# Start-up of the mixer's first chunk: split first weight units, wider transpose banks, constant loads moved to another queue, SBUF layout phase

A Trainium2 kernel in raw Bass, reviewed for correctness before it was run.

## The reference

~~~python
import jax, jax.numpy as jnp
from jax import lax
import numpy as np
D_MODEL = 1024
BATCH = 1
SEQ = 2048
DEPTH = 1
D_MIX = D_MODEL
D_POOL = D_MIX // 2
POOL_WINDOWS = (2, 4, 8, 16)
N_POOL_GROUPS = len(POOL_WINDOWS)
POOL_GROUP = D_POOL // N_POOL_GROUPS
D_CONV = D_MIX - D_POOL
CONV_WIDTH = 3
D_PROJ = D_POOL + 3 * D_CONV
N_EXPERTS = 16
N_EXPERT_GROUPS = 4
EXPERTS_PER_GROUP = N_EXPERTS // N_EXPERT_GROUPS
TOP_K = 2
D_EXPERT = D_MODEL // 2
EXPERT_BLOCK = 128
ALPHA = float((2 * DEPTH) ** 0.25)
BETA = float((8 * DEPTH) ** -0.25)
LN_EPS = 1e-5
kernel_name = "hybrid_pool_conv_grouped_moe_deepnorm"
def layer_norm(x, g, b):
    xf = x.astype(jnp.float32)
    mu = jnp.mean(xf, axis=-1, keepdims=True)
    xc = xf - mu
    var = jnp.mean(xc * xc, axis=-1, keepdims=True)
    return (xc * lax.rsqrt(var + LN_EPS) * g + b).astype(x.dtype)
def causal_multiscale_pool(v, pool_w, pool_scale):
    bsz, s, _ = v.shape
    vf = v.astype(jnp.float32)
    csum = jnp.cumsum(vf, axis=1)
    n_avail = jnp.arange(1, s + 1, dtype=jnp.float32)
    outs = []
    for g, win in enumerate(POOL_WINDOWS):
        sl = slice(g * POOL_GROUP, (g + 1) * POOL_GROUP)
        cg = csum[..., sl]
        prev = jnp.pad(cg, ((0, 0), (win, 0), (0, 0)))[:, :s]
        mean = (cg - prev) / jnp.minimum(n_avail, float(win))[None, :, None]
        outs.append(mean - vf[..., sl])
    pooled = jnp.stack(outs, axis=2).astype(v.dtype)
    mixed = jnp.einsum("bsgc,gcd->bsgd", pooled, pool_w).reshape(bsz, s, D_POOL)
    return mixed * pool_scale
def gated_short_conv(gate_b, gate_c, u, conv_w, conv_b):
    z = gate_c * u
    y = lax.conv_general_dilated(
        z, conv_w[:, None, :], window_strides=(1,), padding=[(CONV_WIDTH - 1, 0)],
        dimension_numbers=("NWC", "WIO", "NWC"), feature_group_count=D_CONV)
    return gate_b * (y + conv_b)
def hybrid_mixer(h, w_in, pool_w, pool_scale, conv_w, conv_b, w_out):
    proj = h @ w_in
    v = proj[..., :D_POOL]
    gb = proj[..., D_POOL:D_POOL + D_CONV]
    gc = proj[..., D_POOL + D_CONV:D_POOL + 2 * D_CONV]
    u = proj[..., D_POOL + 2 * D_CONV:]
    pool_out = causal_multiscale_pool(v, pool_w, pool_scale)
    conv_out = gated_short_conv(gb, gc, u, conv_w, conv_b)
    return jnp.concatenate([pool_out, conv_out], axis=-1) @ w_out
def grouped_moe(x, w_router, router_bias, w1, w3, w2):
    t, d = x.shape
    probs = jax.nn.softmax((x @ w_router).astype(jnp.float32), axis=-1)
    sel = probs + router_bias.astype(jnp.float32)
    grp_score = lax.top_k(sel.reshape(t, N_EXPERT_GROUPS, EXPERTS_PER_GROUP), 2)[0].sum(-1)
    gidx = jnp.argmax(grp_score, axis=-1)
    gmask = jnp.arange(N_EXPERT_GROUPS)[None, :] == gidx[:, None]
    emask = jnp.repeat(gmask, EXPERTS_PER_GROUP, axis=1)
    _, eidx = lax.top_k(jnp.where(emask, sel, -jnp.inf), TOP_K)
    gate = jnp.take_along_axis(probs, eidx, axis=-1)
    gate = gate / jnp.sum(gate, axis=-1, keepdims=True)
    m = t * TOP_K
    flat_e = eidx.reshape(m).astype(jnp.int32)
    flat_tok = jnp.arange(m, dtype=jnp.int32) // TOP_K
    order = jnp.argsort(flat_e, stable=True)
    e_sorted = flat_e[order]
    counts = jnp.bincount(flat_e, length=N_EXPERTS)
    starts = jnp.cumsum(counts) - counts
    padded = ((counts + EXPERT_BLOCK - 1) // EXPERT_BLOCK) * EXPERT_BLOCK
    pend = jnp.cumsum(padded)
    pstarts = pend - padded
    rank = jnp.arange(m, dtype=jnp.int32) - starts[e_sorted]
    dest_sorted = (pstarts[e_sorted] + rank).astype(jnp.int32)
    dest = jnp.zeros((m,), jnp.int32).at[order].set(dest_sorted)
    n_rows = ((m + EXPERT_BLOCK - 1) // EXPERT_BLOCK + N_EXPERTS) * EXPERT_BLOCK
    n_blocks = n_rows // EXPERT_BLOCK
    xbuf = jnp.zeros((n_rows, d), x.dtype).at[dest].set(x[flat_tok])
    blk_start = jnp.arange(n_blocks, dtype=jnp.int32) * EXPERT_BLOCK
    blk_e = jnp.minimum(jnp.searchsorted(pend, blk_start, side="right"), N_EXPERTS - 1)
    def expert_block(args):
        xb, e = args
        hid = jax.nn.silu(xb @ w1[e]) * (xb @ w3[e])
        return hid @ w2[e]
    ybuf = lax.map(expert_block, (xbuf.reshape(n_blocks, EXPERT_BLOCK, d), blk_e))
    ybuf = ybuf.reshape(n_rows, d)
    y = ybuf[dest].reshape(t, TOP_K, d) * gate[..., None].astype(x.dtype)
    return jnp.sum(y, axis=1)
def setup_inputs(seed: int = 0) -> dict:
    key = jax.random.key(seed)
    ks = jax.random.split(key, 20)
    f32 = jnp.float32
    nrm = lambda k, shape: jax.random.normal(k, shape, f32)
    return {
        "x": nrm(ks[0], (BATCH, SEQ, D_MODEL)),
        "ln_in_g": 1.0 + 0.02 * nrm(ks[1], (D_MODEL,)),
        "ln_in_b": 0.02 * nrm(ks[2], (D_MODEL,)),
        "w_in": nrm(ks[3], (DEPTH, D_MODEL, D_PROJ)) * D_MODEL ** -0.5,
        "pool_w": nrm(ks[4], (DEPTH, N_POOL_GROUPS, POOL_GROUP, POOL_GROUP)) * POOL_GROUP ** -0.5,
        "pool_scale": 1.0 + 0.1 * nrm(ks[5], (DEPTH, D_POOL)),
        "conv_w": nrm(ks[6], (DEPTH, CONV_WIDTH, D_CONV)) * CONV_WIDTH ** -0.5,
        "conv_b": 0.02 * nrm(ks[7], (DEPTH, D_CONV)),
        "w_out": nrm(ks[8], (DEPTH, D_MIX, D_MODEL)) * (D_MIX ** -0.5 * BETA),
        "ln1_g": 1.0 + 0.02 * nrm(ks[9], (DEPTH, D_MODEL)),
        "ln1_b": 0.02 * nrm(ks[10], (DEPTH, D_MODEL)),
        "w_router": nrm(ks[11], (D_MODEL, N_EXPERTS)) * D_MODEL ** -0.5,
        "router_bias": 0.01 * nrm(ks[12], (N_EXPERTS,)),
        "exp_w1": nrm(ks[13], (DEPTH, N_EXPERTS, D_MODEL, D_EXPERT)) * D_MODEL ** -0.5,
        "exp_w3": nrm(ks[14], (DEPTH, N_EXPERTS, D_MODEL, D_EXPERT)) * D_MODEL ** -0.5,
        "exp_w2": nrm(ks[15], (DEPTH, N_EXPERTS, D_EXPERT, D_MODEL)) * (D_EXPERT ** -0.5 * BETA),
        "ln2_g": 1.0 + 0.02 * nrm(ks[16], (DEPTH, D_MODEL)),
        "ln2_b": 0.02 * nrm(ks[17], (DEPTH, D_MODEL)),
    }
def reference(x, ln_in_g, ln_in_b, w_in, pool_w, pool_scale, conv_w, conv_b, w_out,
              ln1_g, ln1_b, w_router, router_bias, exp_w1, exp_w3, exp_w2, ln2_g, ln2_b):
    bsz, s, d = x.shape
    h = layer_norm(x, ln_in_g, ln_in_b)
    for l in range(DEPTH):
        mix = hybrid_mixer(h, w_in[l], pool_w[l], pool_scale[l], conv_w[l], conv_b[l], w_out[l])
        h = layer_norm(ALPHA * h + mix, ln1_g[l], ln1_b[l])
        ffn = grouped_moe(h.reshape(bsz * s, d), w_router, router_bias,
                          exp_w1[l], exp_w3[l], exp_w2[l]).reshape(bsz, s, d)
        h = layer_norm(ALPHA * h + ffn, ln2_g[l], ln2_b[l])
    return h
_drawn_inputs = setup_inputs
def setup_inputs(seed=0):
    import zlib
    import numpy as np
    out = dict(_drawn_inputs(seed))
    spreads = {}
    factors = {}
    for name, (base, spread) in spreads.items():
        noise = np.random.default_rng([zlib.crc32(name.encode()), seed]).standard_normal(out[name].shape)
        drawn = base * np.exp(spread * noise) if base else spread * noise
        out[name] = __import__('jax').numpy.asarray(drawn.astype(out[name].dtype))
    for name, factor in factors.items():
        out[name] = (out[name] * factor).astype(out[name].dtype)
    return out
~~~

## The kernel before

This version passed the check below.

Parts that the change does not touch are left out, as marked.

~~~python
from contextlib import ExitStack
import numpy as np
import concourse.bass as bass
import concourse.mybir as mybir
F32 = mybir.dt.float32
F32R = mybir.dt.float32r
I32 = mybir.dt.int32
U32 = mybir.dt.uint32
ACT = mybir.ActivationFunctionType
ALU = mybir.AluOpType
AX = mybir.AxisListType
P = 128
SEQ = 2048
D = 1024
KT = D // P
CHUNK = 512
NCH = SEQ // CHUNK
TPC = CHUNK // P
NT = SEQ // P
WINDOWS = (2, 4, 8, 16)
NG = len(WINDOWS)
HIST = 16
CONV_W = 3
NE = 16
NEG = 4
EPG = NE // NEG
DE = 512
FT = DE // P
ALPHA = float(2.0 ** 0.25)
EPS = 1e-5
UNIT = 2048
RING = 8
RING1 = 4
CU = 12
EU = 6
MU = NCH * CU
NB = 48
NBP = NB + 1
HOT_T = NT // 2
LAST = 4096.0
BIG = 1.0e30
DVE_PER_CHUNK = 62
ALIGN = 128
class Chain:
    def __init__(self, eng, sem):
        self.eng, self.sem, self.n, self.turn, self.per = eng, sem, 0, None, 0
    def mark(self, ins):
        ins.then_inc(self.sem, 1)
        self.n += 1
        return self.n if self.turn is None else self.turn * self.per + self.n
    def need(self, value):
        self.eng.wait_ge(self.sem, value)
    def link(self, ins):
# ... lines 54 to 61 left out
def build(nc, x, ln_in_g, ln_in_b, w_in, pool_w, pool_scale, conv_w, conv_b, w_out, ln1_g, ln1_b,
          w_router, router_bias, exp_w1, exp_w3, exp_w2, ln2_g, ln2_b, out):
    h0_dram = nc.dram_tensor("h0_scratch", (SEQ, D), F32).ap()
    h1_dram = nc.dram_tensor("h1_scratch", (SEQ, D), F32).ap()
    sum_dram = nc.dram_tensor("sum_scratch", (SEQ, D), F32).ap()
    x_rows, out_rows = x[0], out[0]
    w_in_v = w_in[0].rearrange("(k p) (s g c) -> p k s g c", p=P, s=4, g=NG)
    w_out_v = w_out[0].rearrange("(a b r p) (n c) -> p b n a r c", p=P, a=2, b=2, n=2)
    w1_v = exp_w1[0].rearrange("(g i) (k p) f -> i g p k f", p=P, g=NEG)
    w3_v = exp_w3[0].rearrange("(g i) (k p) f -> i g p k f", p=P, g=NEG)
    w2_v = exp_w2[0].rearrange("(g i) (k p) n -> i g p k n", p=P, g=NEG)
    with ExitStack() as ctx:
        def sb(name, shape, dt=F32):
            return ctx.enter_context(nc.sbuf_tensor(name, shape, dt))
        def sem(name):
            return ctx.enter_context(nc.semaphore(name))
        def aligned(name):
            gap = -((nc.sbuf_base + 31) // 32 * 32) % ALIGN
            if gap:
                sb(name, [P, gap // 4])
        ring_hi = sb("ring_hi", [P, RING, UNIT], F32R)
        ring_hi_end = nc.sbuf_base
        ring_lo = sb("ring_lo", [P, RING, UNIT], F32R)
        ring_lo_end = nc.sbuf_base
        stage = sb("stage", [P, 2, UNIT])
        ident = sb("ident", [P, P])
        gate = sb("gate", [P, NBP])
        token = sb("token", [P, NBP], U32)
        gat_now = sb("gat_now", [P, 1], U32)
        sum_now = sb("sum_now", [P, 1], U32)
        put_now = sb("put_now", [P, 1], U32)
        out_now = sb("out_now", [P, 1], U32)
        table = sb("table", [P, 2, NBP], I32)
        nblocks = sb("nblocks", [P, 3], I32)
        half = sb("half", [P, 1])
        ARENA = 15488
        aligned("arena_pad")
        arena = sb("arena", [P, ARENA])
        arena_at = nc.sbuf_base - 4 * ARENA
        LOW = ARENA - (EU - 2) * UNIT
        class Place:
            def __init__(self, at=arena_at, end=arena_at + 4 * LOW):
                self.at, self.end = at, end
            def __call__(self, name, shape, dt=F32):
                size = 4 * int(np.prod(shape[1:]))
                step = ALIGN if size >= 512 else 32
# ... lines 108 to 117 left out
        wr = m("wr", [P, KT, NE])
        stats = m("stats", [P, 2, 6])
        mv = m("mv", [P, 2])
        vareps = m("vareps", [P, 1])
        rstd = m("rstd", [P, 1])
        assert m.at <= arena_at + 4 * (LOW + UNIT)
        g_in = m("g_in", [P, D])
        b_in = m("b_in", [P, D])
        hrow = m("hrow", [P, 2, D])
        vext = m("vext", [P, HIST + CHUNK])
        sum_a = m("sum_a", [P, HIST + CHUNK])
        sum_b = m("sum_b", [P, HIST + CHUNK])
        zext = m("zext", [P, CONV_W - 1 + CHUNK])
        cacc = m("cacc", [P, CHUNK])
        pw_hi = m("pw_hi", [P, NG, P], F32R)
        pw_lo = m("pw_lo", [P, NG, P], F32R)
        vhist = m("vhist", [P, NG, HIST])
        zhist = m("zhist", [P, NG, CONV_W - 1])
        edge = m("edge", [P, NG, HIST])
        cw = m("cw", [P, CONV_W, NG])
        cb = m("cb", [P, NG])
        ps = m("ps", [P, NG])
        pw_raw = h1t[:, 0:NG, :]
        r = Place(ring_hi_end - 4 * 2 * UNIT, ring_hi_end)
        NTE = [P, NT, NE]
# ... lines 143 to 211 left out
        e = Place(ring_hi_end - 4 * (RING - EU) * UNIT, ring_hi_end)
        g_2 = e("g_2", [P, D])
        b_2 = e("b_2", [P, D])
        rrow = e("rrow", [P, D])
        nrow = e("nrow", [P, D])
        acc = [ctx.enter_context(nc.psum_tensor(f"acc{i}", [P, 512], F32)) for i in range(4)]
        aux = ctx.enter_context(nc.psum_tensor("aux", [P, 512], F32))
        tp = [ctx.enter_context(nc.psum_tensor(f"tp{i}", [P, 4, P], F32)) for i in range(2)]
        logits = ctx.enter_context(nc.psum_tensor("logits", [P, 512], F32))
        last_banks = [tp, [a[:].rearrange("p (q t) -> p q t", t=P) for a in acc[0:2]]]
        ht_v = [a[:, RING1:RING1 + 2, :].rearrange("p u (k t) -> p (u k) t", t=CHUNK) for a in (ring_hi, ring_lo)]
        mix_v = [a[:, RING1 + 2:RING, :].rearrange("p u (k t) -> p (u k) t", t=CHUNK) for a in (ring_hi, ring_lo)]
        s_gin = sem("ln_in_loaded")
        s_const = sem("const_loaded")
        s_cset = sem("const_set")
        s_pw = sem("pool_w_split")
        s_stage = [sem(f"stage{j}_in") for j in range(EU)]
        s_hi = sem("unit_hi")
        s_lo = sem("unit_lo")
# ... lines 231 to 308 left out
        block = ctx.enter_context(nc.Block())
        def bc(ap, n=P):
            return ap.rearrange("(a d) -> a d", a=1).to_broadcast([n, ap.shape[0]])
        N_CONST = 7
        @block.sync
        def _(sp):
# ... lines 315 to 325 left out
            def x_first(t):
                sp.dma_start(hres[:, t, :], x_rows[t * P:(t + 1) * P, :]).then_inc(s_x0[t], 16)
            x_first(0)
            sp.dma_start(g_in[:], bc(ln_in_g)).then_inc(s_gin, 16)
            sp.dma_start(b_in[:], bc(ln_in_b)).then_inc(s_gin, 16)
            x_first(1)
            for j in range(CU):
                if j >= 2:
                    sp.wait_ge(s_lo, j - 1)
                load_mixer(j)
                if j < 2:
                    x_first(j + 2)
            with sp.Fori(1, NCH) as c:
                for j in range(CU):
                    sp.wait_ge(s_lo, c * CU + j - 1)
                    load_mixer(j)
            def load_expert(ex, j):
# ... lines 343 to 347 left out
            for j in (0, 1, 4, 2, 3, 5):
                if j < 2:
                    sp.wait_ge(s_lo, MU - 1 + j)
                elif j == 4:
                    sp.wait_ge(s_mix, 2 * NCH * NG)
# ... lines 353 to 359 left out
                    load_expert(ex, j)
        @block.tensor
        def _(pe):
            def three(dst, w_hi, w_lo, x_hi, x_lo, start, stop):
                nc.tensor.matmul(dst, w_hi, x_hi, start=start, stop=False)
                nc.tensor.matmul(dst, w_hi, x_lo, start=False, stop=False)
                return nc.tensor.matmul(dst, w_lo, x_hi, start=False, stop=stop)
            def unit_cols(slot, lo, n):
                return [a[:, slot, lo:lo + n] for a in (ring_hi, ring_lo)]
            def section(slot, which, bank):
                for k in range(KT):
                    w = unit_cols(slot, (2 * k + which) * P, P)
                    mm = three(acc[bank][:], *w, ht_v[0][:, k, :], ht_v[1][:, k, :], k == 0, k == KT - 1)
                return mm
            def transpose_tile(rows, sem_out):
                for b in range(2):
                    for q in range(4):
                        k = 4 * b + q
                        mm = nc.tensor.transpose(tp[b][:, q, :], rows[:, k * P:(k + 1) * P], ident[:])
                    mm.then_inc(sem_out, 1)
            def tr_tile(c, t):
                pe.wait_ge(s_h, c * TPC + t + 1)
                if not (isinstance(c, int) and c == 0 and t == 0):
                    pe.wait_ge(s_trlo, (c * TPC + t) * 2)
                if t == 0 and not (isinstance(c, int) and c <= 1):
                    pe.wait_ge(s_h1tc, (c - 1) * TPC * 2)
                transpose_tile(hres[:, t, :] if isinstance(c, int) and c == 0 else hrow[:, t % 2, :], s_tr)
            def pool_map(c, g):
                if isinstance(c, int) and c == 0 and g == 0:
                    pe.wait_ge(s_pw, 2)
                    pe.wait_ge(s_const, 16 * N_CONST)
                pe.wait_ge(s_polo, c * NG + g + 1)
                if not (isinstance(c, int) and c == 0 and g == 0):
                    pe.wait_ge(s_mix, (c * NG + g) * 2)
                three(aux[:], pw_hi[:, g, :], pw_lo[:, g, :], mix_v[0][:, g, :], mix_v[1][:, g, :], True, True)\
                    .then_inc(s_pm, 1)
# ... lines 396 to 400 left out
            def route_tile(c, t):
                pe.wait_ge(s_h1tc, (c * TPC + t + 1) * 2)
                tile = (c * TPC + t)
                dst = logits[:, bass.ds(tile * NE, NE)]
                for k in range(KT):
                    mm = nc.tensor.matmul(dst, h1t[:, k, :], wr[:, k, :], start=(k == 0), stop=(k == KT - 1))
                mm.then_inc(s_log, 1)
            LAST = NCH - 1
            def chunk(c, first, last):
                for j in range(8):
                    g = j // 2
                    pe.wait_ge(s_lo, c * CU + j + 1)
                    if j == 0:
                        pe.wait_ge(s_trlo, (c + 1) * TPC * 2)
                    slot = j % RING1
                    for which in range(2):
                        sct = (j % 2) * 2 + which
                        if g == 0 and not first:
                            pe.wait_ge(s_res, c * 2 * TPC - TPC + sct + 1)
                        if g > 0:
                            pe.wait_ge(s_free[sct], c * NG + g)
                        section(slot, which, sct).then_inc(s_sec[sct], 1)
                    if j % 2 == 0 and g > 0:
                        pool_map(c, g - 1)
# ... lines 425 to 429 left out
                def half(j, t, n, b):
# ... lines 431 to 436 left out
                    if b == 1:
                        mm.then_inc(s_out, 1)
                    return mm
                for j in range(8, 10 if last else CU):
# ... lines 441 to 445 left out
                    if j == 9:
                        pe.wait_ge(s_mix, (c * NG + 4) * 2)
                    pe.wait_ge(s_lo, c * CU + j + 1)
                    for t in range(TPC):
                        if j == 8:
# ... lines 451 to 456 left out
                    if b == 0:
                        mm.then_inc(s_used, 1)
                    if not last and j < CU - 1:
                        tr_tile(c + 1, j - 7)
                if last:
                    pe.wait_ge(s_lo, c * CU + CU)
                    for t in range(TPC):
                        pe.wait_ge(s_res, c * 2 * TPC + t + 1)
                        half(10, t, 1, 0)
                        half(11, t, 1, 1)
            pe.wait_ge(s_cset, 1)
            for t in range(TPC):
                tr_tile(0, t)
            chunk(0, True, False)
            with pe.Fori(1, NCH - 1) as c:
                chunk(c, False, False)
            chunk(LAST, False, True)
            def h1_last(t):
                pe.wait_ge(s_h1, LAST * TPC + t + 1)
                if t < 2:
                    pe.wait_ge(s_res, NCH * 2 * TPC)
                else:
                    pe.wait_ge(s_h1tc, (LAST * TPC + t - 1) * 2)
                for b in range(2):
                    for q in range(4):
                        k = 4 * b + q
                        mm = nc.tensor.transpose(last_banks[t % 2][b][:, q, :], hres[:, t, k * P:(k + 1) * P], ident[:])
                    mm.then_inc(s_h1t, 1)
            def route_last(t):
                pe.wait_ge(s_h1tc, (LAST * TPC + t + 1) * 2)
                tile = LAST * TPC + t
                for k in range(KT):
                    mm = nc.tensor.matmul(logits[:, tile * NE:(tile + 1) * NE], (h1t, h1t_b)[t % 2][:, k, :], wr[:, k, :],
                                          start=(k == 0), stop=(k == KT - 1))
                mm.then_inc(s_log, 1)
            h1_last(0)
            for t in range(TPC):
# ... lines 494 to 499 left out
            nc.tensor.matmul(acc[0][:, 0:256], upper[:], flat, start=True, stop=True)
            nc.tensor.matmul(acc[1][:, 0:256], ones[:], flat, start=True, stop=True).then_inc(s_pre, 1)
            for k in range(2):
                for t in range(NT):
                    if t % HOT_T == 0:
                        pe.wait_ge(s_hot, 2 * k + t // HOT_T + 1)
                    mm = nc.tensor.matmul(acc[2][:, 0:2 * NBP], hot_r[:, k, t, :],
                                          hot_b[:, k, t].rearrange("p v b -> p (v b)"),
                                          start=k == 0 and t == 0, stop=k == 1 and t == NT - 1)
            mm.then_inc(s_lst, 1)
            def x_tile(b):
                pe.wait_ge(s_gat, b * 16 + 16)
                if not (isinstance(b, int) and b == 0):
                    pe.wait_ge(s_xtlo, b * 2)
                transpose_tile(xg[:], s_xt)
            def up(e_of, which, used):
                for h in range(2):
                    pe.wait_ge(s_elo[which], e_of * 2 + h + 1)
                    for q in range(4):
                        k = 4 * h + q
                        xs = unit_cols(2 * which + h, q * 512, 512)
                        mm = three(acc[which][:], xt_hi[:, k, :], xt_lo[:, k, :], *xs,
                                   k == 0, k == KT - 1)
                mm.then_inc(used, 1)
            def down(e_of):
                for h in range(2):
                    pe.wait_ge(s_elo[2], e_of * 2 + h + 1)
                    for q in range(2):
                        k = 2 * h + q
                        for n in range(2):
                            xs = unit_cols(4 + h, q * 1024 + n * 512, 512)
                            mm = three(acc[2 + n][:], ht_hi[:, k, :], ht_lo[:, k, :], *xs,
                                       k == 0, k == FT - 1)
                mm.then_inc(s_w2, 1)
            def hid_tile(b):
                pe.wait_ge(s_hid, b + 1)
                if not (isinstance(b, int) and b == 0):
                    pe.wait_ge(s_htlo, b)
                for q in range(FT):
                    mm = nc.tensor.transpose(aux[:, q * P:(q + 1) * P], hid[:, q * P:(q + 1) * P], ident[:])
                mm.then_inc(s_htr, 1)
            pe.wait_ge(s_tab, 1)
            nb = pe.value_load(nblocks[0:1, 0:1], min_val=NE, max_val=NB)
# ... lines 543 to 566 left out
        def _(act):
            def split_hi(slot_in, landed, slot):
                act.wait_ge(s_stage[slot_in], landed)
                nc.scalar.copy(ring_hi[:, slot:slot + 1, :], staged(slot_in)).then_inc(s_hi, 1)
            def split_hi_expert(ex, j):
                act.wait_ge(s_stage[j], (ex + 1) * 16 + (MU // 2 * 32 if j < 2 else 0))
                nc.scalar.copy(ring_hi[:, j:j + 1, :], staged(j)).then_inc(s_ehi[j // 2], 1)
            def unit_ahead(c, j, last):
                ja = j + RING1 - 1
# ... lines 576 to 579 left out
                if not (isinstance(c, int) and c == 0 and j == 0):
                    if j == 0:
                        act.wait_ge(s_out, c * 2 * TPC)
                    elif j < 9:
                        q = (j - 1) // 2
                        act.wait_ge(s_sec[3 if (j - 1) % 2 else 1], c * NG + q + 1)
                    elif j == 10:
                        act.wait_ge(s_out, c * 2 * TPC + TPC)
                    else:
                        act.wait_ge(s_used, c * 2 + (1 if j == 9 else 2))
                split_hi(slot_in, landed, ja % RING1)
            def tr_hi(c, t):
                for b in range(2):
                    act.wait_ge(s_tr, (c * TPC + t) * 2 + b + 1)
                    nc.scalar.copy(ht_v[0][:, 4 * b:4 * b + 4, t * P:(t + 1) * P], tp[b][:]).then_inc(s_trhi, 1)
            def pool_mix_hi(c, g):
                act.wait_ge(s_pm, c * NG + g + 1)
                nc.scalar.activation(mix_v[0][:, g, :], aux[:], ACT.Copy, scale=ps[:, g:g + 1]).then_inc(s_pmhi, 1)
            def conv_mix_hi(c, g):
                act.wait_ge(s_cv, c * NG + g + 1)
                nc.scalar.copy(mix_v[0][:, NG + g, :], cacc[:]).then_inc(s_cvhi, 1)
            def h1t_copy(c, t):
                for b in range(2):
                    act.wait_ge(s_h1t, (c * TPC + t) * 2 + b + 1)
                    nc.scalar.copy(h1t[:, 4 * b:4 * b + 4, :], tp[b][:]).then_inc(s_h1tc, 1)
            def alpha_h1(c, t):
                act.wait_ge(s_h1out[t], c * 16 + 16)
                act.wait_ge(s_h1t, (c * TPC + t + 1) * 2)
                nc.scalar.mul(hres[:, t, :], hres[:, t, :], ALPHA).then_inc(s_ah, 1)
                act.wait_ge(s_ah, c * TPC + t + 1)
                act.dma_start(sum_dram[bass.ds((c * TPC + t) * P, P), :], hres[:, t, :]).then_inc(s_ahout[t], 16)
            def res_load(c, t):
                act.wait_ge(s_ahout[t], c * 16)
                act.wait_ge(s_h0out[t], c * 16)
                act.dma_start(hres[:, t, :], h0_dram[bass.ds((c * TPC + t) * P, P), :]).then_inc(s_hres[t], 16)
            def chunk(c, first, last):
                for j in range(CU):
                    if j == 9:
                        pool_mix_hi(c, 3)
                    unit_ahead(c, j, last)
                    g = j // 2
                    if not first and 3 <= j < 7:
                        h1t_copy(c - 1, j - 3)
                    if not first and 4 <= j < 8:
                        alpha_h1(c - 1, j - 4)
                    if not first and 5 <= j < 9:
                        res_load(c, j - 5)
                    if j < 8 and j % 2 == 0:
                        if g > 0:
                            conv_mix_hi(c, g - 1)
                        if not (first and g == 0):
                            act.wait_ge(s_cv, c * NG + g)
                        act.wait_ge(s_sec[1], c * NG + g + 1)
                        nc.scalar.copy(zext[:, 2:], acc[1][:]).then_inc(s_free[1], 1)
                    if j < 8 and j % 2 == 1:
                        if g > 0:
# ... lines 636 to 639 left out
                        nc.scalar.activation(cacc[:], zext[:, 2:], ACT.Identity, scale=cw[:, 2, g:g + 1],
                                             bias=cb[:, g:g + 1]).then_inc(s_zt, 1)
                        act.wait_ge(s_sec[2], c * NG + g + 1)
                        if not (first and g == 0):
                            act.wait_ge(s_pool, c * NG + g)
                        nc.scalar.copy(vext[:, HIST:], acc[2][:]).then_inc(s_free[2], 1)
                        act.wait_ge(s_pool, c * NG + g + 1)
                        nc.scalar.copy(mix_v[0][:, g, :], sum_a[:, HIST:]).then_inc(s_pohi, 1)
                    if last and j == 9:
                        act.wait_ge(s_used, c * 2 + 1)
                        split_hi_expert(0, 0)
                    if last and j == 10:
                        act.wait_ge(s_out, c * 2 * TPC + TPC)
                        split_hi_expert(0, 1)
                        act.wait_ge(s_sec[3], NCH * NG)
                        split_hi_expert(0, 4)
                    if j == 8:
                        conv_mix_hi(c, 3)
                        if not last:
                            tr_hi(c + 1, 0)
                    if 9 <= j and not last:
                        tr_hi(c + 1, j - 8)
            for t in range(TPC):
                tr_hi(0, t)
                if t < 2:
                    split_hi(t, 32, t)
            split_hi(0, 64, 2)
            act.wait_ge(s_const, 16 * N_CONST)
            nc.scalar.copy(pw_hi[:], pw_raw).then_inc(s_pw, 1)
            chunk(0, True, False)
            with act.Fori(1, NCH - 1) as c:
                chunk(c, False, False)
            chunk(NCH - 1, False, True)
            act.wait_ge(s_out, NCH * 2 * TPC)
            for t in range(TPC):
                if t >= 2:
                    split_hi_expert(0, t)
                for b in range(2):
# ... lines 678 to 690 left out
            def x_hi(b):
                for h in range(2):
                    act.wait_ge(s_xt, b * 2 + h + 1)
                    nc.scalar.copy(xt_hi[:, 4 * h:4 * h + 4, :], tp[h][:]).then_inc(s_xthi, 1)
            def hid_hi(b):
                act.wait_ge(s_htr, b + 1)
                nc.scalar.copy(ht_hi[:], aux[:].rearrange("p (k t) -> p k t", t=P)).then_inc(s_hthi, 1)
            def silu(b):
                act.wait_ge(s_w1, b + 1)
                if not (isinstance(b, int) and b == 0):
                    act.wait_ge(s_hid, b)
                nc.scalar.activation(act_a[:], acc[0][:], ACT.Silu).then_inc(s_silu, 1)
            def final_scale(b):
                act.wait_ge(s_fr, b + 1)
                act.wait_ge(s_fm, b + 1)
                nc.scalar.mul(nrow[:], nrow[:], frstd[:]).then_inc(s_fn, 1)
            def units_hi(ex, w):
                for j in (2 * w, 2 * w + 1):
                    split_hi_expert(ex, j)
            def turn(b, first):
                e_of = act.value_load(table[0:1, 0, bass.ds(b, 1)], min_val=0, max_val=NE - 1)
                ends = act.value_load(table[0:1, 1, bass.ds(b, 1)], min_val=0, max_val=1)
# ... lines 713 to 730 left out
            act.wait_ge(s_plist, 1)
            act.dma_start(g_2[:], bc(ln2_g[0])).then_inc(s_fg, 16)
            act.dma_start(b_2[:], bc(ln2_b[0])).then_inc(s_fg, 16)
            turn(0, True)
            turn(1, False)
# ... lines 736 to 741 left out
        def _(dve):
            ch = Chain(dve, s_dve)
            V = nc.vector
            def split_lo(slot_in, count, slot):
                dve.wait_ge(s_hi, count)
                hi, lo = (a[:, slot:slot + 1, :] for a in (ring_hi, ring_lo))
                V.tensor_tensor(lo, staged(slot_in), hi.bitcast(F32), ALU.subtract).then_inc(s_lo, 1)
            def unit_ahead(c, j, last):
                ja = j + RING1 - 1
                if ja >= CU and last:
                    return
                split_lo(ja % 2, c * CU + ja + 1, ja % RING1)
            def norm_stats(rows):
                V.bn_stats(stats[:, 0, :], rows[:, 0:512])
                ch.link(V.bn_stats(stats[:, 1, :], rows[:, 512:1024]))
                carry(dve, s_dve_past)
                ch.link(V.bn_aggr(mv[:], stats[:].rearrange("p a b -> p (a b)")))
                V.tensor_scalar(vareps[:], mv[:, 1:2], EPS, None, ALU.add).then_inc(s_ve, 1)
            def norm_rows(n, rows, g, b, done):
                ch.link(V.scalar_tensor_tensor(out=rows, in0=rows, scalar=mv[:, 0:1], in1=g, op0=ALU.subtract, op1=ALU.mult))
                dve.wait_ge(s_rstd, n + 1)
                V.scalar_tensor_tensor(out=rows, in0=rows, scalar=rstd[:], in1=b, op0=ALU.mult, op1=ALU.add).then_inc(done, 1)
            def ln_h(c, t, n):
                if isinstance(c, int) and c == 0:
                    rows = hres[:, t, :]
                    dve.wait_ge(s_x0[t], 16)
                else:
                    rows = hrow[:, t % 2, :]
                    dve.wait_ge(s_x[t % 2], ((c - 1) * 2 + t // 2 + 1) * 16)
                norm_stats(rows)
                if isinstance(c, int) and c == 0 and t == 0:
                    dve.wait_ge(s_gin, 32)
                norm_rows(n, rows, g_in[:], b_in[:], s_h)
            def ln_h1(c, t, n):
                rows = hres[:, t, :]
                dve.wait_ge(s_res, c * 2 * TPC + TPC + t + 1)
                norm_stats(rows)
                norm_rows(n, rows, g_1[:], b_1[:], s_h1)
            def tr_lo(c, t):
                for b in range(2):
                    dve.wait_ge(s_trhi, (c * TPC + t) * 2 + b + 1)
                    cols = (slice(None), slice(4 * b, 4 * b + 4), slice(t * P, (t + 1) * P))
                    V.tensor_tensor(ht_v[1][cols], tp[b][:], ht_v[0][cols].bitcast(F32), ALU.subtract).then_inc(s_trlo, 1)
            def z_rows(c, g):
                dve.wait_ge(s_sec[0], c * NG + g + 1)
                dve.wait_ge(s_free[1], c * NG + g + 1)
                ch.mark(V.tensor_copy(zext[:, 0:2], zhist[:, g, :]))
                V.tensor_tensor(zext[:, 2:], zext[:, 2:], acc[0][:], ALU.mult).then_inc(s_z, 1)
                dve.wait_ge(s_z, c * NG + g + 1)
                V.tensor_copy(zhist[:, g, :], zext[:, CHUNK:]).then_inc(s_free[0], 1)
            def pool_rows(c, g):
                w = WINDOWS[g]
# ... lines 794 to 811 left out
                ch.link(V.tensor_tensor(sum_a[:, HIST:2 * HIST], sum_a[:, HIST:2 * HIST], vext[:, HIST:2 * HIST], ALU.subtract))
                V.tensor_copy(vhist[:, g, :], vext[:, CHUNK:]).then_inc(s_pool, 1)
            def conv_rows(c, g):
                dve.wait_ge(s_zt, c * NG + g + 1)
# ... lines 816 to 819 left out
            def pooled_split(c, g):
                dve.wait_ge(s_pohi, c * NG + g + 1)
                V.tensor_tensor(mix_v[1][:, g, :], sum_a[:, HIST:], mix_v[0][:, g, :].bitcast(F32),
                                ALU.subtract).then_inc(s_polo, 1)
            def gate_rows(c, g):
                dve.wait_ge(s_sec[3], c * NG + g + 1)
                V.tensor_tensor(cacc[:], cacc[:], acc[3][:], ALU.mult).then_inc(s_cv, 1)
            def conv_lo(c, g):
                dve.wait_ge(s_cvhi, c * NG + g + 1)
                V.tensor_tensor(mix_v[1][:, NG + g, :], cacc[:], mix_v[0][:, NG + g, :].bitcast(F32),
                                ALU.subtract).then_inc(s_mix, 1)
            def pool_mix_lo(c, g):
                dve.wait_ge(s_pmhi, c * NG + g + 1)
                V.scalar_tensor_tensor(out=mix_v[1][:, g, :], in0=aux[:], scalar=ps[:, g:g + 1],
                                       in1=mix_v[0][:, g, :].bitcast(F32), op0=ALU.mult,
                                       op1=ALU.subtract).then_inc(s_mix, 1)
            def residual(c, n, t):
                if n == 0:
# ... lines 838 to 845 left out
            def first_expert_lo(j):
                dve.wait_ge(s_ehi[j // 2], j % 2 + 1)
                V.tensor_tensor(ring_lo[:, j:j + 1, :], staged(j), ring_hi[:, j:j + 1, :].bitcast(F32),
                                ALU.subtract).then_inc(s_elo[j // 2], 1)
            def chunk(c, first, last):
                n = [TPC if first else (c - 1) * 8 + 2 * TPC]
                def nth():
                    n[0] = n[0] + 1
                    return n[0] - 1
                for j in range(CU):
                    if j == 9:
                        pool_mix_lo(c, 3)
                    if j == 10:
                        for t in range(TPC):
                            residual(c, 0, t)
                    unit_ahead(c, j, last)
                    g = j // 2
                    if j < 8 and j % 2 == 0:
                        z_rows(c, g)
                        if g > 0:
                            conv_lo(c, g - 1)
                    if j < 8 and j % 2 == 1:
                        if g > 0:
                            pool_mix_lo(c, g - 1)
                        pool_rows(c, g)
                        conv_rows(c, g)
                        pooled_split(c, g)
# ... lines 873 to 901 left out
                        if j == 10:
                            first_expert_lo(1)
                            first_expert_lo(4)
                        if j == 11:
                            for t in range(TPC):
                                residual(c, 1, t)
                                ln_h1(c, t, 8 * NCH - TPC + t)
            ln_h(0, 0, 0)
            ln_h(0, 1, 1)
            for t in range(TPC):
                tr_lo(0, t)
                if t < 2:
                    ln_h(0, t + 2, t + 2)
                if t == 0:
                    split_lo(0, 1, 0)
            for j in range(1, RING1 - 1):
                split_lo(j % 2, j + 1, j)
            dve.wait_ge(s_pw, 1)
            V.tensor_tensor(pw_lo[:], pw_raw, pw_hi[:].bitcast(F32), ALU.subtract).then_inc(s_pw, 1)
            dve.wait_ge(s_cset, 2)
            for g, w in enumerate(WINDOWS):
                ins = V.tensor_scalar(edge[:, g, :], edge[:, g, :], float(w), None, ALU.min)
            ch.link(ins)
            ch.link(V.reciprocal(edge[:], edge[:]))
            chunk(0, True, False)
            with dve.Fori(1, NCH - 1) as c:
                ch.enter(c - 1, DVE_PER_CHUNK)
                chunk(c, False, False)
# ... lines 930 to 949 left out
            V.tensor_tensor(pos(t_a), lg_pos, row_a[:].unsqueeze(2).unsqueeze(3).to_broadcast(POS4),
                            ALU.subtract).then_inc(s_ex, 1)
            dve.wait_ge(s_exd, 1)
            red(row_b[:], prob[:], ALU.add)
# ... lines 954 to 1023 left out
            HOTB, HOTR = [P, NT, NBP], [P, HOT_T, P]
# ... lines 1025 to 1130 left out
        def _(pool):
            G = nc.gpsimd
# ... lines 1133 to 1146 left out
            def h_norm(c, t, n):
                inv_root(n)
                pool.wait_ge(s_h, c * TPC + t + 1)
                carry(pool, s_pool_past)
                pool.dma_start(h0_dram[tile_rows(c, t), :], hrow[:, t % 2, :]).then_inc(s_h0out[t], 16)
            def x_load(c, t):
                if t >= 2:
                    pool.wait_ge(s_tr, (c * TPC + t - 1) * 2)
                    pool.wait_ge(s_h0out[t - 2], c * 16)
                elif not (isinstance(c, int) and c == 1):
                    pool.wait_ge(s_tr, (c * TPC + t - 1) * 2)
                    pool.wait_ge(s_h0out[t + 2], (c - 1) * 16)
                carry(pool, s_pool_past)
                pool.dma_start(hrow[:, t % 2, :], x_rows[tile_rows(c, t), :]).then_inc(s_x[t % 2], 16)
            def h1_norm(c, t, n):
                inv_root(n)
                pool.wait_ge(s_h1, c * TPC + t + 1)
                carry(pool, s_pool_past)
                pool.dma_start(h1_dram[tile_rows(c, t), :], hres[:, t, :]).then_inc(s_h1out[t], 16)
            def chunk(c, first, last):
                n = TPC if first else (c - 1) * 8 + 2 * TPC
                if not last:
# ... lines 1169 to 1174 left out
                if not last:
                    h_norm(c + 1, 0, n)
                    h_norm(c + 1, 1, n + 1)
                    x_load(c + 1, 2)
                    x_load(c + 1, 3)
                    h_norm(c + 1, 2, n + 2)
                    h_norm(c + 1, 3, n + 3)
            for t in range(TPC):
                inv_root(t)
            with nc.allow_non_contiguous_dma(reason="small vectors by channel"):
                pool.dma_start(cw[:], conv_w[0].rearrange("w (g p) -> p w g", p=P)).then_inc(s_const, 16)
                pool.dma_start(cb[:], conv_b[0].rearrange("(g p) -> p g", p=P)).then_inc(s_const, 16)
                pool.dma_start(ps[:], pool_scale[0].rearrange("(g p) -> p g", p=P)).then_inc(s_const, 16)
            pool.dma_start(pw_raw, pool_w[0].rearrange("g c d -> c g d")).then_inc(s_const, 16)
            pool.dma_start(wr[:], w_router.rearrange("(k p) e -> p k e", p=P)).then_inc(s_const, 16)
            pool.dma_start(g_1[:], bc(ln1_g[0])).then_inc(s_const, 16)
            pool.dma_start(b_1[:], bc(ln1_b[0])).then_inc(s_const, 16)
            chunk(0, True, False)
            with pool.Fori(1, NCH - 1) as c:
                chunk(c, False, False)
            chunk(NCH - 1, False, True)
            for t in range(TPC):
                h1_norm(NCH - 1, t, 8 * NCH - TPC + t)
            pool.wait_ge(s_out, NCH * 2 * TPC)
            pool.dma_start(bias_bc[:], bc(router_bias)).then_inc(s_rin, 16)
            G.iota(iota_e[:], pattern=[[1, NE]], base=0, channel_multiplier=0, allow_small_or_imprecise_dtypes=True)
            G.iota(iota_k[:], pattern=[[P, NE]], base=0, channel_multiplier=0, allow_small_or_imprecise_dtypes=True)
# ... lines 1202 to 1290 left out
_INS = ["x", "ln_in_g", "ln_in_b", "w_in", "pool_w", "pool_scale", "conv_w", "conv_b", "w_out", "ln1_g", "ln1_b",
        "w_router", "router_bias", "exp_w1", "exp_w3", "exp_w2", "ln2_g", "ln2_b"]
def kernel(**inputs):
# ... lines 1294 to 1297 left out
    for name in _INS:
        a = np.ascontiguousarray(inputs[name])
        arrays[f"in_{name}"] = a
        args.append(nc.dram_tensor(f"in_{name}", a.shape, mybir.dt.from_np(a.dtype), kind="ExternalInput").ap())
    out = nc.dram_tensor("out", (1, SEQ, D), F32, kind="ExternalOutput").ap()
# ... lines 1303 to 1306 left out
~~~

## The change

The change shortens the time before the first projection matmuls. Tile 1 is transposed into two idle accumulator banks, so it need not wait for tile 0. The first two weight units then run over the first 256 token columns while tiles 2 and 3 are still being normalised and transposed, and over the other 256 columns afterwards. Constant loads move from the GpSimd queue to the ScalarE queue, the pool-weight split moves into the chunk, and the arena is placed at the ring's address phase modulo 512.

~~~diff
--- before.py
+++ after.py
@@ -40,8 +40,9 @@
 LAST = 4096.0
 BIG = 1.0e30
 DVE_PER_CHUNK = 62
 ALIGN = 128
+PHASE = 512
 class Chain:
     def __init__(self, eng, sem):
         self.eng, self.sem, self.n, self.turn, self.per = eng, sem, 0, None, 0
     def mark(self, ins):
@@ -74,14 +75,15 @@
         def sb(name, shape, dt=F32):
             return ctx.enter_context(nc.sbuf_tensor(name, shape, dt))
         def sem(name):
             return ctx.enter_context(nc.semaphore(name))
-        def aligned(name):
-            gap = -((nc.sbuf_base + 31) // 32 * 32) % ALIGN
+        def aligned(name, to):
+            gap = (to - (nc.sbuf_base + 31) // 32 * 32) % PHASE
             if gap:
                 sb(name, [P, gap // 4])
         ring_hi = sb("ring_hi", [P, RING, UNIT], F32R)
         ring_hi_end = nc.sbuf_base
+        ring_at = ring_hi_end - 4 * RING * UNIT
         ring_lo = sb("ring_lo", [P, RING, UNIT], F32R)
         ring_lo_end = nc.sbuf_base
         stage = sb("stage", [P, 2, UNIT])
         ident = sb("ident", [P, P])
@@ -94,9 +96,9 @@
         table = sb("table", [P, 2, NBP], I32)
         nblocks = sb("nblocks", [P, 3], I32)
         half = sb("half", [P, 1])
         ARENA = 15488
-        aligned("arena_pad")
+        aligned("arena_pad", ring_at)
         arena = sb("arena", [P, ARENA])
         arena_at = nc.sbuf_base - 4 * ARENA
         LOW = ARENA - (EU - 2) * UNIT
         class Place:
@@ -123,15 +125,15 @@
         assert m.at <= arena_at + 4 * (LOW + UNIT)
         g_in = m("g_in", [P, D])
         b_in = m("b_in", [P, D])
         hrow = m("hrow", [P, 2, D])
+        pw_hi = m("pw_hi", [P, NG, P], F32R)
+        pw_lo = m("pw_lo", [P, NG, P], F32R)
         vext = m("vext", [P, HIST + CHUNK])
         sum_a = m("sum_a", [P, HIST + CHUNK])
         sum_b = m("sum_b", [P, HIST + CHUNK])
         zext = m("zext", [P, CONV_W - 1 + CHUNK])
         cacc = m("cacc", [P, CHUNK])
-        pw_hi = m("pw_hi", [P, NG, P], F32R)
-        pw_lo = m("pw_lo", [P, NG, P], F32R)
         vhist = m("vhist", [P, NG, HIST])
         zhist = m("zhist", [P, NG, CONV_W - 1])
         edge = m("edge", [P, NG, HIST])
         cw = m("cw", [P, CONV_W, NG])
@@ -217,8 +219,9 @@
         acc = [ctx.enter_context(nc.psum_tensor(f"acc{i}", [P, 512], F32)) for i in range(4)]
         aux = ctx.enter_context(nc.psum_tensor("aux", [P, 512], F32))
         tp = [ctx.enter_context(nc.psum_tensor(f"tp{i}", [P, 4, P], F32)) for i in range(2)]
         logits = ctx.enter_context(nc.psum_tensor("logits", [P, 512], F32))
+        first_banks = [tp, [a[:].rearrange("p (q t) -> p q t", t=P) for a in acc[2:4]], tp, tp]
         last_banks = [tp, [a[:].rearrange("p (q t) -> p q t", t=P) for a in acc[0:2]]]
         ht_v = [a[:, RING1:RING1 + 2, :].rearrange("p u (k t) -> p (u k) t", t=CHUNK) for a in (ring_hi, ring_lo)]
         mix_v = [a[:, RING1 + 2:RING, :].rearrange("p u (k t) -> p (u k) t", t=CHUNK) for a in (ring_hi, ring_lo)]
         s_gin = sem("ln_in_loaded")
@@ -365,26 +368,40 @@
                 nc.tensor.matmul(dst, w_hi, x_lo, start=False, stop=False)
                 return nc.tensor.matmul(dst, w_lo, x_hi, start=False, stop=stop)
             def unit_cols(slot, lo, n):
                 return [a[:, slot, lo:lo + n] for a in (ring_hi, ring_lo)]
-            def section(slot, which, bank):
+            def section(slot, which, bank, cols=slice(0, CHUNK)):
                 for k in range(KT):
                     w = unit_cols(slot, (2 * k + which) * P, P)
-                    mm = three(acc[bank][:], *w, ht_v[0][:, k, :], ht_v[1][:, k, :], k == 0, k == KT - 1)
+                    mm = three(acc[bank][:, cols], *w, ht_v[0][:, k, cols], ht_v[1][:, k, cols], k == 0, k == KT - 1)
                 return mm
-            def transpose_tile(rows, sem_out):
+            def first_units():
+                for h in range(2):
+                    pe.wait_ge(s_trlo, 4 * h + 4)
+                    for j in range(2):
+                        pe.wait_ge(s_lo, j + 1)
+                        for which in range(2):
+                            mm = section(j, which, 2 * j + which, slice(h * 2 * P, (h + 1) * 2 * P))
+                            if h == 1:
+                                mm.then_inc(s_sec[2 * j + which], 1)
+                            elif j == 0 and which == 1:
+                                tr_tile(0, 2)
+                            elif j == 1 and which == 0:
+                                tr_tile(0, 3)
+            def transpose_tile(rows, sem_out, banks=tp):
                 for b in range(2):
                     for q in range(4):
                         k = 4 * b + q
-                        mm = nc.tensor.transpose(tp[b][:, q, :], rows[:, k * P:(k + 1) * P], ident[:])
+                        mm = nc.tensor.transpose(banks[b][:, q, :], rows[:, k * P:(k + 1) * P], ident[:])
                     mm.then_inc(sem_out, 1)
             def tr_tile(c, t):
                 pe.wait_ge(s_h, c * TPC + t + 1)
-                if not (isinstance(c, int) and c == 0 and t == 0):
+                if not (isinstance(c, int) and c == 0 and t < 2):
                     pe.wait_ge(s_trlo, (c * TPC + t) * 2)
                 if t == 0 and not (isinstance(c, int) and c <= 1):
                     pe.wait_ge(s_h1tc, (c - 1) * TPC * 2)
-                transpose_tile(hres[:, t, :] if isinstance(c, int) and c == 0 else hrow[:, t % 2, :], s_tr)
+                transpose_tile(hres[:, t, :] if isinstance(c, int) and c == 0 else hrow[:, t % 2, :], s_tr,
+                               first_banks[t] if isinstance(c, int) and c == 0 else tp)
             def pool_map(c, g):
                 if isinstance(c, int) and c == 0 and g == 0:
                     pe.wait_ge(s_pw, 2)
                     pe.wait_ge(s_const, 16 * N_CONST)
@@ -406,9 +423,11 @@
                     mm = nc.tensor.matmul(dst, h1t[:, k, :], wr[:, k, :], start=(k == 0), stop=(k == KT - 1))
                 mm.then_inc(s_log, 1)
             LAST = NCH - 1
             def chunk(c, first, last):
-                for j in range(8):
+                if first:
+                    first_units()
+                for j in range(2 if first else 0, 8):
                     g = j // 2
                     pe.wait_ge(s_lo, c * CU + j + 1)
                     if j == 0:
                         pe.wait_ge(s_trlo, (c + 1) * TPC * 2)
@@ -464,9 +483,9 @@
                         pe.wait_ge(s_res, c * 2 * TPC + t + 1)
                         half(10, t, 1, 0)
                         half(11, t, 1, 1)
             pe.wait_ge(s_cset, 1)
-            for t in range(TPC):
+            for t in range(2):
                 tr_tile(0, t)
             chunk(0, True, False)
             with pe.Fori(1, NCH - 1) as c:
                 chunk(c, False, False)
@@ -590,9 +609,10 @@
                 split_hi(slot_in, landed, ja % RING1)
             def tr_hi(c, t):
                 for b in range(2):
                     act.wait_ge(s_tr, (c * TPC + t) * 2 + b + 1)
-                    nc.scalar.copy(ht_v[0][:, 4 * b:4 * b + 4, t * P:(t + 1) * P], tp[b][:]).then_inc(s_trhi, 1)
+                    bank = first_banks[t] if isinstance(c, int) and c == 0 else tp
+                    nc.scalar.copy(ht_v[0][:, 4 * b:4 * b + 4, t * P:(t + 1) * P], bank[b][:]).then_inc(s_trhi, 1)
             def pool_mix_hi(c, g):
                 act.wait_ge(s_pm, c * NG + g + 1)
                 nc.scalar.activation(mix_v[0][:, g, :], aux[:], ACT.Copy, scale=ps[:, g:g + 1]).then_inc(s_pmhi, 1)
             def conv_mix_hi(c, g):
@@ -611,14 +631,26 @@
             def res_load(c, t):
                 act.wait_ge(s_ahout[t], c * 16)
                 act.wait_ge(s_h0out[t], c * 16)
                 act.dma_start(hres[:, t, :], h0_dram[bass.ds((c * TPC + t) * P, P), :]).then_inc(s_hres[t], 16)
+            def load_consts():
+                with nc.allow_non_contiguous_dma(reason="small vectors by channel"):
+                    act.dma_start(cw[:], conv_w[0].rearrange("w (g p) -> p w g", p=P)).then_inc(s_const, 16)
+                    act.dma_start(cb[:], conv_b[0].rearrange("(g p) -> p g", p=P)).then_inc(s_const, 16)
+                    act.dma_start(ps[:], pool_scale[0].rearrange("(g p) -> p g", p=P)).then_inc(s_const, 16)
+                act.dma_start(pw_raw, pool_w[0].rearrange("g c d -> c g d")).then_inc(s_const, 16)
+                act.dma_start(wr[:], w_router.rearrange("(k p) e -> p k e", p=P)).then_inc(s_const, 16)
+                act.dma_start(g_1[:], bc(ln1_g[0])).then_inc(s_const, 16)
+                act.dma_start(b_1[:], bc(ln1_b[0])).then_inc(s_const, 16)
             def chunk(c, first, last):
                 for j in range(CU):
                     if j == 9:
                         pool_mix_hi(c, 3)
                     unit_ahead(c, j, last)
                     g = j // 2
+                    if first and j == 1:
+                        act.wait_ge(s_const, 16 * N_CONST)
+                        nc.scalar.copy(pw_hi[:], pw_raw).then_inc(s_pw, 1)
                     if not first and 3 <= j < 7:
                         h1t_copy(c - 1, j - 3)
                     if not first and 4 <= j < 8:
                         alpha_h1(c - 1, j - 4)
@@ -662,11 +694,11 @@
             for t in range(TPC):
                 tr_hi(0, t)
                 if t < 2:
                     split_hi(t, 32, t)
+                if t == 1:
+                    load_consts()
             split_hi(0, 64, 2)
-            act.wait_ge(s_const, 16 * N_CONST)
-            nc.scalar.copy(pw_hi[:], pw_raw).then_inc(s_pw, 1)
             chunk(0, True, False)
             with act.Fori(1, NCH - 1) as c:
                 chunk(c, False, False)
             chunk(NCH - 1, False, True)
@@ -770,8 +802,10 @@
                     dve.wait_ge(s_x[t % 2], ((c - 1) * 2 + t // 2 + 1) * 16)
                 norm_stats(rows)
                 if isinstance(c, int) and c == 0 and t == 0:
                     dve.wait_ge(s_gin, 32)
+                if isinstance(c, int) and c == 0 and t == 2:
+                    tr_lo(0, 1)
                 norm_rows(n, rows, g_in[:], b_in[:], s_h)
             def ln_h1(c, t, n):
                 rows = hres[:, t, :]
                 dve.wait_ge(s_res, c * 2 * TPC + TPC + t + 1)
@@ -780,9 +814,11 @@
             def tr_lo(c, t):
                 for b in range(2):
                     dve.wait_ge(s_trhi, (c * TPC + t) * 2 + b + 1)
                     cols = (slice(None), slice(4 * b, 4 * b + 4), slice(t * P, (t + 1) * P))
-                    V.tensor_tensor(ht_v[1][cols], tp[b][:], ht_v[0][cols].bitcast(F32), ALU.subtract).then_inc(s_trlo, 1)
+                    bank = first_banks[t] if isinstance(c, int) and c == 0 else tp
+                    V.tensor_tensor(ht_v[1][cols], bank[b][:], ht_v[0][cols].bitcast(F32), ALU.subtract)\
+                        .then_inc(s_trlo, 1)
             def z_rows(c, g):
                 dve.wait_ge(s_sec[0], c * NG + g + 1)
                 dve.wait_ge(s_free[1], c * NG + g + 1)
                 ch.mark(V.tensor_copy(zext[:, 0:2], zhist[:, g, :]))
@@ -859,8 +895,11 @@
                         for t in range(TPC):
                             residual(c, 0, t)
                     unit_ahead(c, j, last)
                     g = j // 2
+                    if first and j == 1:
+                        dve.wait_ge(s_pw, 1)
+                        V.tensor_tensor(pw_lo[:], pw_raw, pw_hi[:].bitcast(F32), ALU.subtract).then_inc(s_pw, 1)
                     if j < 8 and j % 2 == 0:
                         z_rows(c, g)
                         if g > 0:
                             conv_lo(c, g - 1)
@@ -907,18 +946,16 @@
                                 residual(c, 1, t)
                                 ln_h1(c, t, 8 * NCH - TPC + t)
             ln_h(0, 0, 0)
             ln_h(0, 1, 1)
-            for t in range(TPC):
-                tr_lo(0, t)
-                if t < 2:
-                    ln_h(0, t + 2, t + 2)
-                if t == 0:
-                    split_lo(0, 1, 0)
-            for j in range(1, RING1 - 1):
-                split_lo(j % 2, j + 1, j)
-            dve.wait_ge(s_pw, 1)
-            V.tensor_tensor(pw_lo[:], pw_raw, pw_hi[:].bitcast(F32), ALU.subtract).then_inc(s_pw, 1)
+            tr_lo(0, 0)
+            split_lo(0, 1, 0)
+            ln_h(0, 2, 2)
+            split_lo(1, 2, 1)
+            ln_h(0, 3, 3)
+            tr_lo(0, 2)
+            tr_lo(0, 3)
+            split_lo(0, 3, 2)
             dve.wait_ge(s_cset, 2)
             for g, w in enumerate(WINDOWS):
                 ins = V.tensor_scalar(edge[:, g, :], edge[:, g, :], float(w), None, ALU.min)
             ch.link(ins)
@@ -1180,16 +1217,8 @@
                     h_norm(c + 1, 2, n + 2)
                     h_norm(c + 1, 3, n + 3)
             for t in range(TPC):
                 inv_root(t)
-            with nc.allow_non_contiguous_dma(reason="small vectors by channel"):
-                pool.dma_start(cw[:], conv_w[0].rearrange("w (g p) -> p w g", p=P)).then_inc(s_const, 16)
-                pool.dma_start(cb[:], conv_b[0].rearrange("(g p) -> p g", p=P)).then_inc(s_const, 16)
-                pool.dma_start(ps[:], pool_scale[0].rearrange("(g p) -> p g", p=P)).then_inc(s_const, 16)
-            pool.dma_start(pw_raw, pool_w[0].rearrange("g c d -> c g d")).then_inc(s_const, 16)
-            pool.dma_start(wr[:], w_router.rearrange("(k p) e -> p k e", p=P)).then_inc(s_const, 16)
-            pool.dma_start(g_1[:], bc(ln1_g[0])).then_inc(s_const, 16)
-            pool.dma_start(b_1[:], bc(ln1_b[0])).then_inc(s_const, 16)
             chunk(0, True, False)
             with pool.Fori(1, NCH - 1) as c:
                 chunk(c, False, False)
             chunk(NCH - 1, False, True)
~~~

## The check

The check is the build for the chip, then a run in the instruction-level simulator with its race detector on. The run must end, and the outputs must be finite and agree with the reference within bounds. The ways it can end:

A. it passes
B. a data race: two accesses to the same memory (SBUF, PSUM or DRAM) that nothing orders, a PSUM bank conflict among them
C. a semaphore race: a wait that different increments can meet, or an increment or clear that is not ordered with a wait and can change what the wait sees
D. deadlock or hang: instructions wait on each other for ever, whether the build finds the cycle, the simulator stops, or the run times out
E. NaN or inf turns up in an output or on the way
F. wrong values: finite, but they differ from the reference by more than the check allows
G. a read of memory that was never written or still holds another tile's data, or an access out of bounds
H. the build refuses the kernel: no space, an operand or instruction that the hardware rules do not allow, or a check of the builder such as low-precision accumulation
I. the chip stops the program with an error

## The review, before the run

**PSUM banks `acc[2]`, `acc[3]`.** `first_banks[1]` lets tile 1's transposes write them with no wait (`t < 2`), and they are fresh then. ScalarE reads them in `tr_hi(0,1)` and VectorE in `tr_lo(0,1)`. The next writer is `section(1, 0, 2, ...)`, behind `pe.wait_ge(s_trlo, 4)` at h=0. VectorE runs `tr_lo(0,0)` (count 2), then `tr_lo(0,1)` inside `ln_h(0,2,2)` (count 4). Each `tr_lo` waits on `s_trhi`, so ScalarE's reads are covered too. Safe.

**Banks `tp`.** Tile 2 waits `s_trlo >= 4` and tile 3 waits `s_trlo >= 6`. Tile 4 in chunk 1 waits 8, as before. Safe.

**Half-bank accumulation.** At h=1, `start=True` on columns 256:512 clears written bits for the whole bank. The Trainium skill's PSUM page says data is kept, and the h=0 group has already stopped, so columns 0:256 survive. `logits` already relies on this. `s_sec` is incremented only at h=1, once per bank, so counts stay at one per group and readers see all 512 columns.

**Ring slots.** `unit_ahead(0,1)` overwrites slot 0 after `s_sec[1] >= 1`, and `unit_ahead(0,2)` overwrites slot 1 after `s_sec[3] >= 1`. Both signals now come after the second pass, so neither unit is replaced between halves.

**Deadlock trace.**
- PE: tiles 0 and 1, `s_trlo` 4, `s_lo` 1, two sections, tile 2 (`s_h` 3), `s_lo` 2, section, tile 3 (`s_h` 4, `s_trlo` 6), section, `s_trlo` 8.
- VectorE: `tr_lo` 0, `split_lo` 0, `ln_h` 2 with `tr_lo` 1, `split_lo` 1, `ln_h` 3, `tr_lo` 2, `tr_lo` 3, `split_lo` 2.
- ScalarE: `tr_hi` 0, unit 0, `tr_hi` 1, unit 1, constants, `tr_hi` 2, `tr_hi` 3, unit 2.

Every wait is met by something earlier in these orders. SP's unit 2 needs `s_lo` 1, unit 3 needs 2 and unit 4 needs 3, all produced before VectorE's chunk. No cycle.

**Constants.** There are seven DMAs of 16, and the wait is 112. ScalarE waits at j=1 before the first use of `cw` and `cb`. VectorE is ordered by `s_pw` and `s_zt`, and PE waits on `s_pw` 2 and `s_const`. Nothing at j=0 reads a constant. `pw_raw` aliases `h1t`, whose first overwrite is in chunk 1. PE's `s_pw` 2 wait precedes the transposes that lead there, so the late `pw_lo` read is safe.

**VectorE chain counts.** The moved operations use their own semaphores, not `ch`, so `DVE_PER_CHUNK` is unaffected. `mv` and `vareps` are not touched by the `tr_lo` inserted between `norm_stats` and `norm_rows`.

**Layout.** Moving `pw_hi` and `pw_lo` changes which expert staging unit covers them, from unit 4 to unit 3. Unit 4's load waits `s_mix >= 32`. That count includes `pool_mix_lo(3,3)`, which follows the last `pool_map`, so the weights are dead. Unit 3 is issued later on the same engine. Reordering keeps the total size: the four padded rows and the 2048-byte blocks add up the same.

**Space.** The tensors before the arena take about 149024 bytes, so the pad grows from 96 to 480. The end is near 211456 plus any base offset, below the roughly 208 KiB usable in the skill's SBUF page. The margin is about 1.5 KB.

The one layout assumption is that `ring_at` is a multiple of 128, since the arena no longer aligns absolutely. A different base would shift `hres` through `wr`.

**Least trust.** ScalarE now writes `ht_v[0][:, 4b:4b+4, 256:384]` while PE reads `ht_v[0][:, k, 0:256]`. It likewise writes tile 1's columns while VectorE reads tile 0's. The bytes are disjoint (columns 256:384 against 0:256 of each 512-column row), but the patterns interleave. Only a detector that works with bounding ranges would object.

**Numerics.** The products and their order over k are unchanged per column.

Chances: A 0.84, B 0.05, C 0.01, D 0.02, E 0.01, F 0.02, G 0.01, H 0.03, I 0.01.

Forecast: A

## The result

The version passed the check. It also gave the right result on a Trainium2 chip.

## Which parts matter

Each of these was run through the same check:

- the change without its part at lines 615 to 774 (from `def chunk(c, first, last):`) of the kernel before: deadlocked ("DeadlockException: Deadlock detected! / simulate(): machine quiescent with 24 timeline(s) still parked — deadlock: /   core 0 I-161: parked on SemWait { wait: SyncWait { sync_type: semaphore, id: 111, ant_name: Some("unit_lo"), wait_mode: sem_ge_imm, wait_value: Some(3), wait_reg: None }, receive_overhead_ns: 0 }")
- the change without its part at lines 784 to 1191 (from `V.tensor_tensor(ht_v[1][cols], tp[b][:], ht_v[0][cols].bitcast(F32), A`) of the kernel before: failed with a data race ("RaceCondition: Single-core race (core 0) / READ(ring_lo) without proper synchronization with prior op WRITE(ring_lo) which is DVE instruction #24, but this READ is only synchronized with DVE instructions through #23. / Prior Instruction I-4270 : DVE TensorTensor wait:S[h_t_hi]>=3 out=[dt.float32r@ring_lo_set+8320:[[16384, 128], [512, 4], [1, 128]]] in=[dt.float32@tp0_set:[[512, 128], [1, 512]], dt.float32@ring_hi_set+8320:[[16384, 128], [512, 4], [1, 128]]] op=AluOpType.subtract  update:S[h_t_lo]++1")

## Why

**Tile 1's residual, the pivot.** VectorE now runs `tr_lo(0, 1)` inside `ln_h(0, 2, 2)`, and its prologue lists only tiles 0, 2 and 3. So `s_trlo` goes 2, 4, 6, 8, with each tile's columns written exactly once. PE's first pass waits on `pe.wait_ge(s_trlo, 4 * h + 4)`, which is 4, and reads columns 0:256. Both partial runs broke this balance, one in each direction.

**One call too few.** Leaving out lines 615 to 774 removes the inserted `tr_lo(0, 1)` while the new prologue stays.
- PE stands at `s_trlo >= 4` in `first_units`, ahead of its `tr_tile(0, 2)`. The count is 2.
- VectorE has done `split_lo(1, 2, 1)` and `ln_h(0, 3, 3)` and stands in `tr_lo(0, 2)`, needing `s_trhi` 5.
- ScalarE stands in `tr_hi(0, 2)`, needing `s_tr` 5, which only PE's `tr_tile(0, 2)` gives.

That is a cycle. The printed wait, `unit_lo` at 3, fits SP's `sp.wait_ge(s_lo, j - 1)` at j = 4 and is a bystander: the third `split_lo` lies behind VectorE's stop. This part also drops the ScalarE constant loads, so its old `s_const` wait would have stuck too. But that wait comes after `split_hi(0, 64, 2)`, so alone it would have let `unit_lo` reach 3.

**One call too many.** Leaving out lines 784 to 1191 keeps the inserted call and restores the old loop, which calls `tr_lo(0, 1)` again. Counting VectorE's compute instructions:
- two `ln_h`: 12
- `tr_lo(0, 0)`: 14
- `ln_h(0, 2, 2)` with the insert: 22
- `split_lo(0, 1, 0)`: 23
- the second `tr_lo(0, 1)` begins at 24

The tool names exactly #24, with the read synchronised through #23. Its output at offset 8320 is 8192 + 128, tile 1's columns in slot 4. PE's waits for `s_trlo` 4 and `s_lo` 1 were already met while a second write was still to come.

**Banks.** Tile 1 goes into `acc[2]` and `acc[3]`. The next writers, `section(1, 0, ...)` and `section(1, 1, ...)`, stand after the wait for 4, which follows both VectorE reads and, through `s_trhi`, both ScalarE reads. Tile 2 reuses `tp` at count 4 and tile 3 at count 6. A `tr_lo` reading `tp` for tile 1 would subtract from the wrong bank; that slip alone was not run.

**Two half-width groups in one bank.** The second pass starts a group in columns 256:512 with `start` set. The first group is already complete, and the clear removes bits, not data. In `first_units`, `s_sec` is raised only under `if h == 1:`, so readers, and the overwrites of slots 0 and 1 through `s_sec[1]` and `s_sec[3]`, wait for both halves. Raising it in each half would let `unit_ahead` replace a unit between passes (not run).

**Interleaved columns.** `tr_hi(0, 2)` writes columns 256:384 of `ht_v[0]` while PE's first-pass `section(1, 0, ...)` reads 0:256, with no order between them. The full version passed, so the detector did not object to these disjoint bytes inside interleaved ranges.

**Constants.** Seven loads of 16 meet `16 * N_CONST`. ScalarE waits at j = 1 before `scale=cw[:, 2, g:g + 1]`, and PE's first `pool_map` waits for `s_pw` 2.

**Not settled.** No run isolates the arena phase, the moved `pw_hi` and `pw_lo`, or the bank table. No timing is shown, so any gain is unknown. The contents of the lines left out are covered by the runs as a whole, not by reading.

## On a chip

The pass leaves open whether silicon keeps columns 0:256 when the second half-bank group clears the bank's written bits; the Trainium skill's PSUM page says that only bits are cleared, and the Trainium2 run gave the right result. That the run would come out right under every timing of the engines rests on the waits in the code and the race detector, not on that run.

## The review in hindsight

The forecast of A was right. The step that decided it was the deadlock trace, above all "VectorE: `tr_lo` 0, `split_lo` 0, `ln_h` 2 with `tr_lo` 1", joined to "Each `tr_lo` waits on `s_trhi`, so ScalarE's reads are covered too". It found the call hidden inside `ln_h` and counted `s_trlo` to 4 before PE's first pass. The two partial runs turn on that same call, missing in one and doubled in the other.

The point given least trust, interleaved columns of `ht_v[0]`, was correctly reduced to disjoint bytes, and the pass confirms that the detector accepts them.

One thing could have been plainer: the trace shows each tile's `tr_lo` once, but the review does not say that a second call would also rewrite columns PE is already reading. That is the race the second partial run reported. It is a gap in the explanation, not in the verdict.

## What to carry to other kernels

When one step of a loop is moved into a helper, write out the engine's new instruction list and check that the step occurs exactly once. One call too few starved a counted wait and closed a cycle; one too many let a reader pass its wait while a further write to the same bytes was still to come. In a deadlock report, the printed wait may belong to a bystander, so trace every engine to its own stopping place. When a matmul is split into two groups by columns of one bank, finish the first group before the second starts and signal readers only after both.
